# A change to a kernel

A Trainium2 kernel in raw Bass. Each change is traced through the code before it is run; then its result is given, and at the end why.

## The inputs

From the reference program:

~~~python
D_MODEL = 1024
BATCH = 1
SEQ = 512
DEPTH = 1
EPS = 1e-6
SSM_EXPAND = 2
D_INNER = SSM_EXPAND * D_MODEL
SSM_HEAD_DIM = 64
N_SSM_HEADS = D_INNER // SSM_HEAD_DIM
N_SSM_GROUPS = 4
D_STATE = 128
SSM_CONV = 4
SSM_CHUNK = 128
CONV_DIM = D_INNER + 2 * N_SSM_GROUPS * D_STATE
D_SC = D_MODEL
SC_CONV = 3
N_ATT_HEADS = 16
ATT_HEAD_DIM = 64
ATT_V_DIM = 64
Q_LORA = 384
KV_LORA = 256
N_IDX_HEADS = 8
D_IDX = 64
TOPK_MAX = 256
Q_BLOCK = 128
ATT_SCALE = ATT_HEAD_DIM ** -0.5
IDX_SCALE = (N_IDX_HEADS * D_IDX) ** -0.5
N_EXPERT_GROUPS = 4
EXPERTS_PER_GROUP = 4
N_EXPERTS = N_EXPERT_GROUPS * EXPERTS_PER_GROUP
D_EXPERT = 512
TOP_K_EXPERTS = 2
SPLIT_SIZES = (D_INNER, CONV_DIM, N_SSM_HEADS,
               D_SC, D_SC, D_SC,
               Q_LORA, KV_LORA, D_IDX, N_IDX_HEADS,
               D_MODEL, D_MODEL, D_MODEL)
SPLIT_POINTS = tuple(int(v) for v in np.cumsum(SPLIT_SIZES)[:-1])
N_IN = int(sum(SPLIT_SIZES))
F32 = jnp.float32
~~~

The reference program's inputs, by name, type and shape:

~~~text
x: float32 [1, 512, 1024]
norm1_g: float32 [1, 1024]
w_in: float32 [1, 1024, 12008]
ssm_conv_w: float32 [1, 4, 3072]
ssm_conv_b: float32 [1, 3072]
ssm_dt_bias: float32 [1, 32]
ssm_a_log: float32 [1, 32]
ssm_d: float32 [1, 32]
ssm_norm_g: float32 [1, 2048]
ssm_w_out: float32 [1, 2048, 1024]
sc_conv_w: float32 [1, 3, 1024]
sc_w_out: float32 [1, 1024, 1024]
att_q_norm_g: float32 [1, 384]
att_kv_norm_g: float32 [1, 256]
idx_k_norm_g: float32 [1, 64]
att_w_uq: float32 [1, 384, 16, 64]
idx_w_q: float32 [1, 384, 8, 64]
att_w_uk: float32 [1, 16, 64, 256]
att_w_uv: float32 [1, 16, 256, 64]
att_w_out: float32 [1, 1024, 1024]
mix_w_out: float32 [1, 1024, 1024]
norm2_g: float32 [1, 1024]
moe_w_group: float32 [1, 1024, 4]
moe_b_group: float32 [1, 4]
moe_w_expert: float32 [1, 1024, 16]
moe_b_expert: float32 [1, 16]
moe_w_gate: float32 [1, 16, 1024, 512]
moe_w_up: float32 [1, 16, 1024, 512]
moe_w_down: float32 [1, 16, 512, 1024]
final_norm_g: float32 [1024]
~~~

## The kernel

This version passes the check below. Parts that the changes do not touch are left out, as marked.

~~~python
from contextlib import ExitStack
import numpy as np
# ... lines 3 to 8 stand in the diff
P = 128
D = 1024
S = 512
KT = D // P
TT = S // P
EPS = 1e-6
D_INNER = 2048
# ... lines 16 to 22 left out
QT = Q_LORA // P
KV_LORA = 256
RT = KV_LORA // P
D_IDX = 64
# ... lines 27 to 33 left out
UNSEEN = -1e38
TAKEN = -3e38
EXPERTS = 16
# ... lines 37 to 42 stand in the diff
C_SC = C_KG + 1
C_CONV = C_SC + KT * SC_TAPS
C_NG = C_CONV + GROUPS * 6 * (TAPS + 1)
C_G2 = C_NG + D_INNER // P
NCOL = C_G2 + KT
# ... lines 48 to 52 left out
NROW = R_RB + EG + EXPERTS
class Marks:
    def __init__(self, eng, sem):
        self.eng, self.sem, self.n, self.base = eng, sem, 0, 0
    def mark(self, ins):
        ins.then_inc(self.sem, 1)
        self.n += 1
    def settle(self):
        self.eng.wait_ge(self.sem, self.base + self.n)
    def loop(self, i, per):
        self.before, self.per = self.n, per
        self.base, self.n = i * per + self.n, 0
    def end(self, reps):
        assert self.n == self.per, (self.n, self.per)
        self.base, self.n = 0, self.before + reps * self.per
def build(nc, t, debug=None):
    with ExitStack() as ctx:
        def sb(name, shape):
            return ctx.enter_context(nc.sbuf_tensor(name, shape, F32))
        sems = {}
        def sem(name):
            if name not in sems:
                sems[name] = ctx.enter_context(nc.semaphore(name))
            return sems[name]
        hT = sb("hT", [P, KT, S])
        gatedT = sb("gatedT", [P, KT, S])
        oT = sb("oT", [P, KT, S])
        WA = sb("WA", [P, 4096])
        WB = sb("WB", [P, 4096])
        WC = sb("WC", [P, 4096])
        WD = sb("WD", [P, 4096])
        arena = sb("arena", [P, 21504])
        cols = sb("cols", [P, NCOL])
        rows = sb("rows", [P, NROW])
        ident = sb("ident", [P, P])
        tri_le = sb("tri_le", [P, P])
        tri_gt = sb("tri_gt", [P, P])
        ones = sb("ones", [P, P])
        small = sb("small", [P, 256])
        dt_sb = sb("dt_sb", [P, TT, SSM_HEADS])
# ... lines 93 to 98 stand in the diff
            if len(shape) == 2:
                ap = ap.rearrange("p (a b) -> p a b", a=shape[0])
            if len(shape) == 3:
                ap = ap.rearrange("p (a b c) -> p a b c", a=shape[0], b=shape[1])
            return ap, at + n
        cqT, at = part(0, QT, S)
        kvn, at = part(at, TT, KV_LORA)
        kvnT, at = part(at, RT, S)
        kidxT, at = part(at, S)
        bias, at_att = part(at, P * (1 + 2 + 3 + 4))
        BIAS_AT = [0, P, 3 * P, 6 * P]
        x_sb, at = part(at_att, TT, D)
        kvraw, at = part(at, TT, KVC)
        qraw, at = part(at, TT, Q_LORA)
        kdup, at = part(at, TT, 2 * D_IDX)
        qiT, at = part(at, 4, S)
        relu, at = part(at, 2, S)
        sc_u, at = part(at, S + SC_TAPS - 1)
        sc_v, at = part(at, S)
        sc_w, at = part(at, S)
        assert at <= 21504
        qlatT, at = part(at_att, HQ * RT, S)
        probs, at = part(at, 4, S)
        PT, at = part(at, 2, TT, HQ * P)
# ... lines 123 to 128 left out
        ynT, at_local = part(0, D_INNER // P, S)
        xsT, at = part(at_local, 6, S)
        conv, at = part(at, 2, S)
        xdt, at = part(at, TT, S)
        xend, at = part(at, 2, S)
        y, at = part(at, TT, S)
        decay, at = part(at, 2, 4, P)
        da_tri, at = part(at, 2, 4, P)
        mix_m, at = part(at, 4, 4, P)
# ... lines 138 to 146 left out
        mergedT, at = part(at_local, KT, S)
        sig, at = part(at, 3, S)
        branch, at = part(at, 2, S)
        x2, at_moe = part(at, TT, D)
        w_merge = WA[:].rearrange("p (k n) -> p k n", k=32)
        w_gates = WB[:, 0:3072].rearrange("p (k j n) -> p k j n", k=KT, j=3)
# ... lines 153 to 170 stand in the diff
        wa_kv = WA[:, 0:KT * KVC].rearrange("p (k n) -> p k n", k=KT)
        wb_q = WB[:, 0:KT * Q_LORA].rearrange("p (k n) -> p k n", k=KT)
        wc_dt = WC[:, 0:KT * SSM_HEADS].rearrange("p (k n) -> p k n", k=KT)
        wd_idx = WD[:, 0:QT * 512].rearrange("p (k n) -> p k n", k=QT)
        w_sc = [w[:, 0:KT * 3 * P].rearrange("p (k j n) -> p k j n", k=KT, j=3) for w in (WA, WB)]
        ms = small[:, 0:4]
        rstd = small[:, 4:8]
        ms2 = small[:, 8:20]
        rstd2 = small[:, 20:32]
        m8 = small[:, 32:40]
        widx = small[:, 40:72].rearrange("p (t h) -> p t h", t=TT)
        powm = small[:, 72:84]
# ... lines 183 to 186 left out
        m16 = small[:, 100:104]
        r16 = small[:, 104:108]
# ... lines 189 to 191 left out
        def _(sp):
            sp.dma_start(x_sb, t["x"].rearrange("t p d -> p t d")).then_inc(sem("x_loaded"), 16)
            sp.dma_start(cols[:], t["cols"]).then_inc(sem("params_loaded"), 16)
            sp.dma_start(rows[:], t["rows"].broadcast_to([P, NROW])).then_inc(sem("params_loaded"), 16)
# ... lines 196 to 217 left out
            def load_group(g, first=False):
                if not first:
                    sp.wait_ge(sem("conv_in"), g * 6 - 2)
                sp.dma_start(WA[:], t["w_ssm_x"][g]).then_inc(sem("w_ssm_x_loaded"), 16)
                if not first:
                    sp.wait_ge(sem("conv_in"), g * 6)
                sp.dma_start(WB[:, 0:2048], t["w_ssm_bc"][g]).then_inc(sem("w_ssm_bc_loaded"), 16)
# ... lines 225 to 228 left out
                sp.dma_start(WC[:], t["w_z"][g]).then_inc(sem("w_z_loaded"), 16)
# ... lines 230 to 234 left out
            sp.dma_start(WA[:], t["w_merge"][0]).then_inc(sem("w_merge_loaded"), 16)
            sp.dma_start(WB[:, 0:3072], t["w_gates"][0]).then_inc(sem("w_gates_loaded"), 16)
            sp.wait_ge(sem("pair_done"), 12 * GROUPS - 8)
# ... lines 238 to 264 stand in the diff
            sp.wait_ge(sem("out_stored"), 16 * TT)
            if debug:
                debug(sp, sem, dict(oT=oT, ynT=ynT, x2=x2, hT=hT, cqT=cqT, kvn=kvn, kvnT=kvnT, kidxT=kidxT, bias=bias, gatedT=gatedT, dt_sb=dt_sb, ex_sb=ex_sb))
        @block.gpsimd
        def _(pool):
            def tri(ap, op, base, mult, step):
# ... lines 271 to 276 stand in the diff
            tri(ident[:], ALU.is_equal, 0, 1, -1)
            tri(tri_le[:], ALU.is_ge, 0, -1, 1)
            tri(tri_gt[:], ALU.is_gt, 0, 1, -1)
            pool.memset(bias[:, 0:P], 0.0).then_inc(sem("bias_zero"), 1)
            pool.wait_ge(sem("bias_zero"), 1)
            pool.affine_select(out=bias[:, 0:P], in_=bias[:, 0:P], compare_op=ALU.is_ge, fill=-BIG, base=0,
# ... lines 283 to 290 stand in the diff
                pool.affine_select(out=dg, in_=dg, compare_op=ALU.is_ge, fill=UNSEEN, base=0,
                                   pattern=[[-1, P]], channel_multiplier=1).then_inc(sem("score_hidden"), 1)
            own = Marks(pool, sem("pool_sc"))
            for u in range(2):
                pool.sem_inc(sem(f"sc_gated{u}"), 1)
            with pool.Fori(0, KT // 2) as i:
                own.loop(i, 2 * 7)
                for u in range(2):
# ... lines 299 to 314 left out
                    pool.tensor_copy(gatedT[:, 2 * i + u, :], sc_w).then_inc(sem(f"sc_gated{u}"), 1)
                own.end(KT // 2)
            with pool.Fori(0, GROUPS) as g:
# ... lines 318 to 324 left out
                for c in range(TT):
                    if c < TT - 1:
# ... lines 327 to 329 left out
                        ex = ex_sb[:, 1, c, bass.ds(g * GH, GH)].unsqueeze(2).to_broadcast([P, GH, HEAD])
                        pool.tensor_tensor(heads(xend[:, c % 2]), heads(xdt[:, c]), ex, ALU.mult).then_inc(sem("xend_ready"), 1)
                        triangle(2 * c + 2)
# ... lines 333 to 342 stand in the diff
            for k in range(KT):
                if k == 0:
# ... lines 345 to 348 left out
            for n, (w, cn, ready) in enumerate((
                    (wa_kv, KVC, "w_kv_loaded"), (wb_q, Q_LORA, "w_q_loaded"), (wc_dt, SSM_HEADS, "w_dt_loaded"))):
                pe.wait_ge(sem(ready), 16)
# ... lines 352 to 363 left out
            for j in range(QT + RT + 1):
# ... lines 365 to 367 left out
                for c in range(TT):
                    src = (qraw[:, c, j * P:(j + 1) * P] if j < QT else
# ... lines 370 to 386 left out
            for b in range(1, TT):
                for h in range(IDX_HEADS):
                    if n >= 2:
                        pe.wait_ge(sem("dots_taken"), n - 1)
                    half = slice(64 * (h % 2), 64 * (h % 2) + 64)
# ... lines 392 to 405 left out
            with pe.Fori(0, TT) as hg:
# ... lines 407 to 409 left out
                def half(h):
# ... lines 411 to 470 left out
                        pe.wait_ge(sem("y_taken"), g * 4 + j + 1)
# ... lines 472 to 531 left out
            pe.wait_ge(sem("y_taken"), 4 * GROUPS + 4)
            for u in range(2):
                pe.wait_ge(sem(f"sc_gated{u}"), KT // 2 + 1)
            with pe.Fori(0, KT) as n:
# ... lines 536 to 542 left out
                for j in range(3):
# ... lines 544 to 546 left out
                    ins.then_inc(sem("gate_done"), 1)
            pe.wait_ge(sem("w_mix_loaded"), 32)
            pe.wait_ge(sem("merged"), KT + 1)
            for b in range(8):
                c, half = b // 2, b % 2
# ... lines 552 to 554 left out
            pe.wait_ge(sem("h2_ready"), TT)
# ... lines 556 to 560 left out
            pe.wait_ge(sem("w_router_loaded"), 16)
            for c in range(TT):
                for k in range(KT):
# ... lines 564 to 588 stand in the diff
            for k in range(KT):
                act.wait_ge(sem("x_turned"), k + 1)
                act.activation(hT[:, k, :], psum[k][:], ACT.Copy, scale=cols[:, C_G1 + k:C_G1 + k + 1]).then_inc(sem("hT_ready"), 1)
            for c in range(TT):
                act.wait_ge(sem("kq_projected"), c + 1)
                act.activation(kvraw[:, c, :], psum[c][:, 0:KVC], ACT.Copy).then_inc(sem("kv_taken"), 1)
            for c in range(TT):
                act.wait_ge(sem("kq_projected"), TT + c + 1)
                act.activation(qraw[:, c, :], psum[4 + c][:, 0:Q_LORA], ACT.Copy).then_inc(sem("q_taken"), 1)
            act.wait_ge(sem("dtabs_ready"), 1)
            act.activation(da_sb[:], da_sb[:], ACT.Exp, scale=-1.0).then_inc(sem("dtexp_ready"), 1)
            act.activation(rows[:, R_ALOG:R_ALOG + SSM_HEADS], rows[:, R_ALOG:R_ALOG + SSM_HEADS], ACT.Exp).then_inc(sem("dtexp_ready"), 1)
            for j in range(QT + RT + 1):
                act.wait_ge(sem("latents_turned"), j + 1)
                src = psum[4 + j % 4][:]
# ... lines 604 to 668 left out
            act.sem_inc(sem("y_taken"), 4)
# ... lines 670 to 673 left out
            with act.Fori(0, GROUPS) as g:
                for j in range(6):
                    act.wait_ge(sem("conv_out"), g * 6 + j + 1)
                    act.activation(xsT[:, j, :], conv[:, j % 2], ACT.Silu,
                                   bias=cols[:, bass.ds(C_CONV + TAPS + g * 30 + j * 5, 1)]).then_inc(sem("conv_ready"), 1)
                for c in range(TT):
                    act.wait_ge(sem("pair_done"), g * 12 + c + 1)
                    act.activation(sz[:, c, :], psum[6 + c % 2][:], ACT.Silu).then_inc(sem("pair_taken"), 1)
                act.wait_ge(sem("b_turned"), g + 1)
                act.activation(b_tok, psum[4][:], ACT.Copy).then_inc(sem("btok_ready"), 1)
# ... lines 684 to 687 left out
                for j in range(4):
                    act.wait_ge(sem("y_turned"), g * 4 + j + 1)
                    act.activation(ynT[:, bass.ds(g * 4 + j, 1), :].rearrange("p o s -> p (o s)"), psum[j][:], ACT.Copy,
                                   scale=cols[:, bass.ds(C_NG + g * 4 + j, 1)]).then_inc(sem("y_taken"), 1)
            act.sem_inc(sem("gate_taken"), 3)
            with act.Fori(0, KT) as n:
                for j in range(3):
                    act.wait_ge(sem("gate_done"), n * 3 + j + 1)
                    act.wait_ge(sem("branch_taken"), n * 3 + j + 1)
                    act.activation(sig[:, j, :], psum[3 + j][:], ACT.Sigmoid).then_inc(sem("gate_taken"), 1)
            for k in range(KT):
                act.wait_ge(sem("h2_turned"), k + 1)
                act.activation(h2T[:, k, :], psum[k][:], ACT.Copy, scale=cols[:, C_G2 + k:C_G2 + k + 1]).then_inc(sem("h2T_ready"), 1)
            act.wait_ge(sem("rt_in"), 1)
# ... lines 702 to 715 stand in the diff
                own.settle()
            dve.tensor_scalar(ms, ms, 1.0 / D, EPS, ALU.mult, ALU.add).then_inc(sem("ms_ready"), 1)
            dve.wait_ge(sem("rstd_ready"), 1)
            for c in range(TT):
                dve.tensor_scalar(x_sb[:, c, :], x_sb[:, c, :], rstd[:, c:c + 1], None, ALU.mult).then_inc(sem("xn_ready"), 1)
# ... lines 721 to 729 left out
            for c in range(TT):
                own.mark(dve.tensor_tensor_reduce(sq[:, 0:Q_LORA], qraw[:, c, :], qraw[:, c, :], 1.0, 0.0, ALU.mult, ALU.add, ms2[:, c:c + 1]))
# ... lines 732 to 738 stand in the diff
                dve.wait_ge(sem("kq_projected"), 2 * TT + c + 1)
                own.mark(dve.tensor_tensor(dt_sb[:, c, :], psum[c][:, 0:SSM_HEADS], dtb, ALU.add))
            own.settle()
# ... lines 742 to 748 stand in the diff
                                                  in1=rows[:, R_KVG:R_KVG + KV_LORA], op0=ALU.mult, op1=ALU.mult))
                for u in range(2):
                    own.mark(dve.tensor_scalar(kdup[:, c, u * D_IDX:(u + 1) * D_IDX], kvraw[:, c, KV_LORA:KV_LORA + D_IDX],
                                               rstd2[:, 8 + c:9 + c], None, ALU.mult))
            own.settle()
            dve.tensor_scalar(widx, kvraw[:, :, KV_LORA + D_IDX:KVC], IDX_SCALE, None, ALU.mult).then_inc(sem("latents_scaled"), 3)
# ... lines 755 to 807 left out
            with dve.Fori(0, TT) as hg:
                def largest(s):
# ... lines 810 to 813 left out
                    dve.tensor_tensor_reduce(probs[:, s % 4, 0:n], psum[2 + s % 2][:, 0:n], bias[:, BIAS_AT[b]:BIAS_AT[b] + n],
                                             1.0, TAKEN, ALU.add, ALU.max, pmax[:, s % 4:s % 4 + 1]).then_inc(sem("logits_taken"), 1)
                    dve.wait_ge(sem("logits_taken"), hg * 16 + s + 1 + 2)
                    dve.tensor_scalar(nmax[:, s % 4:s % 4 + 1], pmax[:, s % 4:s % 4 + 1], -ATT_SCALE, None, ALU.mult).then_inc(sem("max_ready"), 1)
                def divide(s):
                    n = (s // HQ + 1) * P
                    dve.wait_ge(sem("exp_done"), hg * 16 + s + 1)
                    dve.reciprocal(pinv[:, s % 4:s % 4 + 1], psums[:, s % 4:s % 4 + 1]).then_inc(sem("pinv_ready"), 1)
                    dve.wait_ge(sem("pinv_ready"), hg * 16 + s + 1)
                    pr = probs[:, s % 4, 0:n]
                    dve.tensor_scalar(pr, pr, pinv[:, s % 4:s % 4 + 1], None, ALU.mult).then_inc(sem("probs_ready"), 1)
                def take_olat(b):
                    for r in range(RT):
                        dve.wait_ge(sem("olat_done"), hg * 8 + 2 * b + r + 1)
# ... lines 828 to 835 left out
                take_olat(TT - 1)
            dve.wait_ge(sem("head_done"), 14 * TT)
# ... lines 838 to 844 stand in the diff
                    w = [cols[:, bass.ds(C_CONV + k + g * 30 + j * 5, 1)] for k in range(TAPS)]
                    a, src = conv[:, j % 2], psum[j][:]
# ... lines 847 to 867 left out
                for c in range(TT):
# ... lines 869 to 872 left out
                    if c < TT - 1:
# ... lines 874 to 876 left out
                        else:
# ... lines 878 to 881 left out
                            dve.tensor_tensor(state, state, psum[5][:], ALU.add).then_inc(sem("state_ready"), 1)
# ... lines 883 to 896 left out
                dve.tensor_scalar(m16, m16, 1.0 / 512, EPS, ALU.mult, ALU.add).then_inc(sem("yms_ready"), 1)
                dve.wait_ge(sem("yrstd_ready"), g + 1)
                for c in range(TT):
                    dve.tensor_scalar(y[:, c], y[:, c], r16[:, c:c + 1], None, ALU.mult).then_inc(sem("yn_ready"), 1)
                own.end(GROUPS)
# ... lines 902 to 908 stand in the diff
                for j in range(3):
                    dve.wait_ge(sem("branch_done"), n * 3 + j + 1)
# ... lines 911 to 913 left out
                    if j == 1:
                        own.mark(dve.tensor_tensor(branch[:, 0], branch[:, 0], branch[:, 1], ALU.add))
                        own.settle()
                    if j == 2:
# ... lines 918 to 925 stand in the diff
                a = x2[:, c, half * 512:(half + 1) * 512]
                own.mark(dve.tensor_tensor(a, a, psum[b][:], ALU.add))
            own.settle()
            def mean_squares(name):
                for c in range(TT):
# ... lines 931 to 938 stand in the diff
                own.mark(ins)
                own.settle()
            def b4(ap, inner):
                return ap.unsqueeze(len(ap.shape)).to_broadcast(list(ap.shape) + [inner])
# ... lines 943 to 948 left out
            def r4(j):
                return rsc[:, j, 0:TT * 4].rearrange("p (c g) -> p c g", c=TT)
# ... lines 951 to 957 stand in the diff
            dve.wait_ge(sem("logits_out"), 1)
            do(dve.tensor_copy(glog, logits[:, :, 0:EG]))
            do(dve.tensor_reduce(gmax, glog, AX_X, ALU.max))
            dve.tensor_tensor(gx, glog, b4(gmax, 4), ALU.subtract).then_inc(sem("rt_in"), 1)
# ... lines 962 to 970 left out
            dve.tensor_tensor(rsc[:, 10, 0:TT], l2, l1, ALU.subtract).then_inc(sem("rt_in"), 1)
            dve.wait_ge(sem("rt_exp"), 2)
            do(dve.tensor_reduce(pg, r4(2), AX_X, ALU.add))
            do(dve.tensor_scalar(g1, rsc[:, 10, 0:TT], 1.0, None, ALU.add))
# ... lines 975 to 1001 stand in the diff
                                         op0=ALU.mult, op1=ALU.mult).then_inc(sem("out_ready"), 1)
def heads(ap):
# ... lines 1004 to 1013 left out
    at = np.cumsum([0] + sizes)
# ... lines 1015 to 1065 left out
~~~

## The check

Each version is built for the chip and then run in the instruction-level simulator with its race detector on. The run must end, and the outputs must be finite and agree with the reference within bounds. A version can fail by a data race, a semaphore race, a deadlock, NaN or inf, wrong values, a read of memory that it has not written, or a refusal by the build. The simulator fills memory that was never written with NaN and refuses most reads of bytes that still belong to an earlier tile.

## Change 1, to the kernel above

~~~diff
--- before.py
+++ after.py
@@ -3,6 +3,8 @@
 import concourse.bass as bass
 from concourse import mybir
 F32 = mybir.dt.float32
+U32 = mybir.dt.uint32
+I32 = mybir.dt.int32
 ALU = mybir.AluOpType
 ACT = mybir.ActivationFunctionType
 AX_X = mybir.AxisListType.X
@@ -37,6 +39,8 @@
 EG = 4
 F_EXP = 512
 FT = F_EXP // P
+EXTRA = 7
+TILES = EXPERTS + EXTRA
 C_G1 = 0
 C_QG = C_G1 + KT
 C_KG = C_QG + QT
@@ -93,6 +97,13 @@
         da_sb = sb("da_sb", [P, TT, SSM_HEADS])
         ex_sb = sb("ex_sb", [P, 3, TT, SSM_HEADS])
         psum = [ctx.enter_context(nc.psum_tensor(f"bank{b}", [P, 512], F32)) for b in range(8)]
+        h2_dram = nc.dram_tensor("h2_dram", (S, D), F32, kind="Internal").ap()
+        y_dram = nc.dram_tensor("y_dram", (TILES * P, D), F32, kind="Internal").ap()
+        token_of = ctx.enter_context(nc.sbuf_tensor("token_of", [P, 24], U32))
+        slot_of = ctx.enter_context(nc.sbuf_tensor("slot_of", [P, 2, TT], U32))
+        extra_of = ctx.enter_context(nc.sbuf_tensor("extra_of", [P, 8], I32))
+        place_now = ctx.enter_context(nc.sbuf_tensor("place_now", [P, 1], U32))
+        iota_i = ctx.enter_context(nc.sbuf_tensor("iota_i", [P, P + TT], I32))
         def part(at, *shape):
             n = int(np.prod(shape))
             ap = arena[:, at:at + n]
@@ -153,18 +164,33 @@
         w_mix = [w[:].rearrange("p (k n) -> p k n", k=KT) for w in (WC, WD)]
         h2, at = part(0, TT, D)
         h2T = hT
-        hidT, at = part(at, FT, S)
-        sg, at = part(at, 2, S)
-        assert at <= at_local
+        f_flat, o_flat = (b[:].rearrange("p k s -> p (k s)") for b in (gatedT, oT))
+        w_exp = [[w.rearrange("p (k n) -> p k n", k=k) for w, k in zip(ws, (KT, KT, FT))]
+                 for ws in ((WA[:], WB[:], WC[:]), (f_flat, o_flat, arena[:, 4096:8192]))]
+        gath, at = part(at_local, 2, D)
+        hgT, at = part(at, 2, KT, P)
+        sg, at = part(at, F_EXP)
+        hid, at = part(at, F_EXP)
+        hidT, at = part(at, FT, P)
+        yt, at = part(at, D)
+        assert at <= at_moe - TT * D
+        pick = arena[:, at_local:at_local + 4 * D].rearrange("p (u m d) -> p u m d", u=2, m=2)
         w_router = WD[:, 0:KT * (EG + EXPERTS)].rearrange("p (k n) -> p k n", k=KT)
         final_g = WD[:, 1024:1024 + D]
-        w_gate = WA[:].rearrange("p (k n) -> p k n", k=KT)
-        w_up = WB[:].rearrange("p (k n) -> p k n", k=KT)
-        w_down = WC[:].rearrange("p (k n) -> p k n", k=FT)
         NR = EG + EXPERTS
         rt = at_moe
         logits, rt = part(rt, TT, NR)
-        rsc, rt = part(rt, 24, TT * EXPERTS)
+        rsc, rt = part(rt, 22, TT * EXPERTS)
+        first, second, chosen, place, ahead, beyond, big = (rsc[:, j, :].rearrange("p (c e) -> p c e", c=TT) for j in (1, 2, 19, 20, 21, 8, 9))
+        count, extras, upto = (rsc[:, 18, 16 * j:16 * j + 16] for j in range(3))
+        tile_at, place_at = (rsc[:, 4, 8 * j:8 * j + 8].rearrange("p (m c) -> p m c", m=2) for j in range(2))
+        extra_at = rsc[:, 4, 16:24]
+        iota_row, rt = part(rt, P)
+        one_extra, rt = part(rt, EXTRA, EXPERTS)
+        token_id, rt = part(rt, TT)
+        at_one = 2048
+        one_hot = WD[:, at_one:at_one + 8 * P].rearrange("p (a j) -> p a j", a=8)
+        tile_hot = WD[:, at_one + 8 * P:at_one + 8 * P + 8 * 24].rearrange("p (a j) -> p a j", a=8)
         assert rt <= 21504
         sc_in = oT[:].rearrange("p k s -> p (k s)")[:, 0:6 * S].rearrange("p (a b c) -> p a b c", a=2, b=3)
         sq = WD[:, 3072:4096]
@@ -238,27 +264,60 @@
             sp.dma_start(WC[:], t["w_mix"][0]).then_inc(sem("w_mix_loaded"), 16)
             sp.wait_ge(sem("y_taken"), 4 * GROUPS + 4)
             sp.dma_start(WD[:], t["w_mix"][1]).then_inc(sem("w_mix_loaded"), 16)
-            sp.dma_start(x2, t["x"].rearrange("t p d -> p t d")).then_inc(sem("x2_loaded"), 16)
+            sp.dma_start(x2, t["x"].rearrange("t p d -> p t d")).then_inc(sem("x_loaded"), 16)
             with sp.Fori(1, KT) as n:
                 sp.wait_ge(sem("branch_done"), n * 3)
                 sp.dma_start(WA[:], t["w_merge"][n]).then_inc(sem("w_merge_loaded"), 16)
                 sp.wait_ge(sem("gate_done"), n * 3)
                 sp.dma_start(WB[:, 0:3072], t["w_gates"][n]).then_inc(sem("w_gates_loaded"), 16)
+            def flat(ap):
+                return ap.rearrange("p k n -> p (k n)")
             sp.wait_ge(sem("branch_done"), KT * 3)
-            sp.dma_start(WA[:], t["w_gate"][0]).then_inc(sem("w_gate_loaded"), 16)
+            sp.dma_start(WA[:], t["w_gate"][0]).then_inc(sem("w_gate0_loaded"), 16)
+            sp.dma_start(flat(w_exp[1][0]), t["w_gate"][1]).then_inc(sem("w_gate1_loaded"), 16)
             sp.wait_ge(sem("gate_done"), KT * 3)
-            sp.dma_start(WB[:], t["w_up"][0]).then_inc(sem("w_up_loaded"), 16)
+            sp.dma_start(WB[:], t["w_up"][0]).then_inc(sem("w_up0_loaded"), 16)
+            sp.dma_start(flat(w_exp[1][1]), t["w_up"][1]).then_inc(sem("w_up1_loaded"), 16)
+            sp.dma_start(flat(w_exp[1][2]), t["w_down"][1]).then_inc(sem("w_down1_loaded"), 16)
             sp.wait_ge(sem("mix_done"), 8)
-            sp.dma_start(WC[:], t["w_down"][0]).then_inc(sem("w_down_loaded"), 16)
+            sp.dma_start(WC[:], t["w_down"][0]).then_inc(sem("w_down0_loaded"), 16)
             sp.dma_start(WD[:, 0:KT * (EG + EXPERTS)], t["w_router"]).then_inc(sem("w_router_loaded"), 16)
-            sp.dma_start(WD[:, 1024:1024 + D], t["final_g"].broadcast_to([P, D])).then_inc(sem("final_g_loaded"), 16)
-            with sp.Fori(1, EXPERTS) as e:
-                sp.wait_ge(sem("gate_up_done"), e * 8 - 1)
-                sp.dma_start(WA[:], t["w_gate"][e]).then_inc(sem("w_gate_loaded"), 16)
-                sp.wait_ge(sem("gate_up_done"), e * 8)
-                sp.dma_start(WB[:], t["w_up"][e]).then_inc(sem("w_up_loaded"), 16)
-                sp.wait_ge(sem("down_done"), e * 8)
-                sp.dma_start(WC[:], t["w_down"][e]).then_inc(sem("w_down_loaded"), 16)
+            sp.dma_start(final_g, t["final_g"].broadcast_to([P, D])).then_inc(sem("final_g_loaded"), 16)
+            sp.wait_ge(sem("h2_ready"), TT)
+            sp.dma_start(h2_dram.rearrange("(c p) d -> p c d", p=P), h2).then_inc(sem("h2_stored"), 16)
+            for at_row, n in ((EXPERTS, TT), (EXPERTS + TT, EXTRA - TT)):
+                sp.dma_start(y_dram[at_row * P:(at_row + n) * P, :].rearrange("(c p) d -> p c d", p=P), h2[:, 0:n, :]).then_inc(sem("rows_filled"), 16)
+            sp.wait_ge(sem("rows_filled"), 32)
+            sp.sem_inc(sem("e_y_stored"), 16)
+            sp.sem_inc(sem("x_y_stored"), 16)
+            def reload(T, u):
+                sp.wait_ge(sem("e_gate_done"), T + 1)
+                sp.dma_start(flat(w_exp[u][0]), t["w_gate"][T + 2]).then_inc(sem(f"w_gate{u}_loaded"), 16)
+                sp.wait_ge(sem("e_up_done"), T + 1)
+                sp.dma_start(flat(w_exp[u][1]), t["w_up"][T + 2]).then_inc(sem(f"w_up{u}_loaded"), 16)
+                sp.wait_ge(sem("e_down_done"), 2 * T + 2)
+                sp.dma_start(flat(w_exp[u][2]), t["w_down"][T + 2]).then_inc(sem(f"w_down{u}_loaded"), 16)
+            def store_rows(T, slot, pre):
+                sp.wait_ge(sem(pre + "y_taken"), 2 * T + 2 + 2)
+                sp.dma_start(y_dram[bass.ds(slot * P, P), :], yt).then_inc(sem(pre + "y_stored"), 16)
+            with sp.Fori(0, EXPERTS // 2 - 1) as i:
+                for u in range(2):
+                    reload(2 * i + u, u)
+                    store_rows(2 * i + u, 2 * i + u, "e_")
+            for T in (EXPERTS - 2, EXPERTS - 1):
+                store_rows(T, T, "e_")
+            sp.wait_ge(sem("planned"), 1)
+            n_extra = sp.value_load(extra_of[0:1, 7:8], min_val=0, max_val=EXTRA)
+            with sp.Fori(0, EXTRA) as x:
+                with sp.If(x < n_extra):
+                    e = sp.value_load(extra_of[0:1, bass.ds(x, 1)], min_val=0, max_val=EXPERTS - 1)
+                    sp.wait_ge(sem("x_y_stored"), x * 16 + 16)
+                    for w, b in zip(("w_gate", "w_up", "w_down"), w_exp[0]):
+                        sp.dma_start(flat(b), t[w][bass.ds(e, 1)].rearrange("o p n -> p (o n)")).then_inc(sem("x_w_loaded"), 16)
+                    store_rows(x, x + EXPERTS, "x_")
+            sp.wait_ge(sem("e_y_stored"), EXPERTS * 16 + 16)
+            sp.wait_ge(sem("x_y_stored"), n_extra * 16 + 16)
+            sp.sem_inc(sem("rows_stored"), 1)
             for c in range(TT):
                 sp.wait_ge(sem("out_ready"), c + 1)
                 sp.dma_start(t["out"][c], x2[:, c, :]).then_inc(sem("out_stored"), 16)
@@ -271,6 +330,8 @@
                 pool.affine_select(out=ap, in_=ones[:], compare_op=op, fill=0.0, base=base,
                                    pattern=[[step, P]], channel_multiplier=mult).then_inc(sem("consts_ready"), 1)
             pool.memset(ones[:], 1.0).then_inc(sem("ones_ready"), 1)
+            pool.iota(iota_i[:, 0:P], pattern=[[1, P]], base=0, channel_multiplier=0).then_inc(sem("iota_ready"), 1)
+            pool.iota(iota_i[:, P:], pattern=[[P, TT]], base=0, channel_multiplier=1).then_inc(sem("iota_ready"), 1)
             pool.memset(powm, -0.5).then_inc(sem("ones_ready"), 1)
             pool.memset(sc_u, 0.0).then_inc(sem("ones_ready"), 1)
             pool.wait_ge(sem("ones_ready"), 3)
@@ -283,8 +344,8 @@
                                pattern=[[-1, P]], channel_multiplier=1).then_inc(sem("consts_ready"), 1)
             pool.wait_ge(sem("ms_ready"), 1)
             pool.tensor_tensor(rstd, ms, powm[:, 0:4], ALU.pow).then_inc(sem("rstd_ready"), 1)
-            pool.wait_ge(sem("ms2_ready"), 1)
-            pool.tensor_tensor(rstd2, ms2, powm[:, 0:12], ALU.pow).then_inc(sem("rstd2_ready"), 1)
+            pool.wait_ge(sem("ms_ready"), 2)
+            pool.tensor_tensor(rstd2, ms2, powm[:, 0:12], ALU.pow).then_inc(sem("rstd_ready"), 1)
             for b in range(1, TT):
                 pool.wait_ge(sem("score_ready"), b)
                 dg = bias[:, BIAS_AT[b] + b * P:BIAS_AT[b] + (b + 1) * P]
@@ -333,10 +394,40 @@
                         triangle(2 * c + 3)
                 pool.wait_ge(sem("yms_ready"), g + 1)
                 pool.tensor_tensor(r16, m16, powm[:, 0:4], ALU.pow).then_inc(sem("yrstd_ready"), 1)
-            pool.wait_ge(sem("ms3_ready"), 1)
-            pool.tensor_tensor(rstd, ms, powm[:, 0:4], ALU.pow).then_inc(sem("rstd3_ready"), 1)
-            pool.wait_ge(sem("ms4_ready"), 1)
-            pool.tensor_tensor(rstd, ms, powm[:, 0:4], ALU.pow).then_inc(sem("rstd4_ready"), 1)
+            pool.wait_ge(sem("ms_ready"), 3)
+            pool.tensor_tensor(rstd, ms, powm[:, 0:4], ALU.pow).then_inc(sem("rstd_ready"), 1)
+            pool.wait_ge(sem("planned"), 1)
+            pool.wait_ge(sem("h2_stored"), 16)
+            for T in range(EXPERTS + 1):
+                if T >= 2:
+                    pool.wait_ge(sem("e_hg_turned"), T - 1)
+                pool.indirect_dma_start(out=gath[:, T % 2, :], out_offset=None, in_=h2_dram,
+                                        in_offset=bass.IndirectOffsetOnAxis(ap=token_of[:, T:T + 1], axis=0)
+                                        ).then_inc(sem(f"e_hg{T % 2}_loaded"), 16)
+            pool.wait_ge(sem("e_hg_turned"), EXPERTS + 1)
+            pool.sem_inc(sem("place_ready"), 1)
+            n_extra = pool.value_load(extra_of[0:1, 7:8], min_val=0, max_val=EXTRA)
+            with pool.Fori(0, EXTRA) as x:
+                with pool.If(x < n_extra):
+                    pool.wait_ge(sem("x_hg_turned"), x + 1)
+                    pool.tensor_tensor(r16, r16, r16, ALU.add)
+                    pool.tensor_copy(place_now[:], token_of[:, bass.ds(x + EXPERTS, 1)]).then_inc(sem("place_ready"), 1)
+                    pool.wait_ge(sem("place_ready"), x + 2)
+                    pool.tensor_tensor(m16, m16, m16, ALU.add)
+                    pool.indirect_dma_start(out=gath[:, 0, :], out_offset=None, in_=h2_dram,
+                                            in_offset=bass.IndirectOffsetOnAxis(ap=place_now[:, 0:1], axis=0)
+                                            ).then_inc(sem("x_hg0_loaded"), 16)
+            pool.wait_ge(sem("rows_stored"), 1)
+            pool.wait_ge(sem("e_hgT_ready"), EXPERTS + 2)
+            for c in range(TT):
+                if c >= 2:
+                    pool.wait_ge(sem("rows_added"), 2 * c - 2)
+                for m in range(2):
+                    pool.indirect_dma_start(out=pick[:, c % 2, m, :], out_offset=None, in_=y_dram,
+                                            in_offset=bass.IndirectOffsetOnAxis(ap=slot_of[:, m, c:c + 1], axis=0)
+                                            ).then_inc(sem(f"rows{c % 2}_loaded"), 16)
+            pool.wait_ge(sem("ms_ready"), 4)
+            pool.tensor_tensor(rstd, ms, powm[:, 0:4], ALU.pow).then_inc(sem("rstd_ready"), 1)
         @block.tensor
         def _(pe):
             pe.wait_ge(sem("consts_ready"), 3)
@@ -564,25 +655,60 @@
                     ins = pe.matmul(psum[7][:, c * NR:(c + 1) * NR], h2T[:, k, c * P:(c + 1) * P], w_router[:, k, :],
                                     start=k == 0, stop=k == KT - 1)
             ins.then_inc(sem("routed"), 1)
-            pe.wait_ge(sem("logits_out"), 1)
-            with pe.Fori(0, EXPERTS) as e:
+            pe.wait_ge(sem("chosen"), 1)
+            for c in range(TT):
+                for d in range(c + 1):
+                    pe.matmul(psum[4][:, c * EXPERTS:(c + 1) * EXPERTS], (tri_le if d == c else ones)[:], chosen[:, d, :],
+                              start=d == 0, stop=d == c)
+            for c in range(TT):
+                ins = pe.matmul(psum[4][:, TT * EXPERTS:(TT + 1) * EXPERTS], ones[:], chosen[:, c, :], start=c == 0, stop=c == TT - 1)
+            ins.then_inc(sem("counted"), 1)
+            pe.wait_ge(sem("one_hot_ready"), 8)
+            for a in range(8):
+                ins = pe.matmul(psum[5][:, 0:24], one_hot[:, a, :], tile_hot[:, a, :], start=a == 0, stop=a == 7)
+            ins.then_inc(sem("placed"), 1)
+            def turn_tokens(T, u, loaded, pre):
+                pe.wait_ge(sem(f"{pre}hg{u}_loaded"), loaded)
+                pe.wait_ge(sem(pre + "hgT_ready"), T + 1)
+                for k in range(KT):
+                    ins = pe.transpose(psum[2 + k // 4][:, k % 4 * P:(k % 4 + 1) * P], gath[:, u, k * P:(k + 1) * P], ident[:])
+                ins.then_inc(sem(pre + "hg_turned"), 1)
+            def expert_tile(T, u, pre, loads, between):
+                pe.wait_ge(sem(pre + "hgT_ready"), T + 2)
+                for j, name in enumerate(("gate", "up")):
+                    pe.wait_ge(sem(loads[j][0]), loads[j][1])
+                    pe.wait_ge(sem(pre + ("sg_ready", "hid_ready")[j]), T + 1)
+                    for k in range(KT):
+                        ins = pe.matmul(psum[j][:], hgT[:, u, k, :], w_exp[u][j][:, k, :], start=k == 0, stop=k == KT - 1)
+                    ins.then_inc(sem(f"{pre}{name}_done"), 1)
+                between()
+                pe.wait_ge(sem(pre + "hid_ready"), T + 2)
+                pe.wait_ge(sem(pre + "hidT_ready"), T + 1)
                 for f in range(FT):
-                    for j, (w, ready) in enumerate(((w_gate, "w_gate_loaded"), (w_up, "w_up_loaded"))):
-                        if f == 0:
-                            pe.wait_ge(sem(ready), e * 16 + 16)
-                        pe.wait_ge(sem("hid_ready"), e * 4 + f + 1)
-                        for k in range(KT):
-                            ins = pe.matmul(psum[2 * j + f % 2][:], w[:, k, f * P:(f + 1) * P], h2T[:, k, :], start=k == 0, stop=k == KT - 1)
-                        ins.then_inc(sem("gate_up_done"), 1)
-                pe.wait_ge(sem("w_down_loaded"), e * 16 + 16)
-                pe.wait_ge(sem("hid_ready"), e * 4 + 4 + 2)
-                for b in range(8):
-                    c, half = b // 2, b % 2
-                    pe.wait_ge(sem("down_taken"), e * 8 + b + 1)
+                    ins = pe.transpose(psum[4][:, f * P:(f + 1) * P], hid[:, f * P:(f + 1) * P], ident[:])
+                ins.then_inc(sem(pre + "hid_turned"), 1)
+                pe.wait_ge(sem(pre + "hidT_ready"), T + 2)
+                pe.wait_ge(sem(loads[2][0]), loads[2][1])
+                for half in range(2):
+                    pe.wait_ge(sem(pre + "y_taken"), 2 * T + half + 1)
                     for f in range(FT):
-                        ins = pe.matmul(psum[4 + b % 4][:], hidT[:, f, c * P:(c + 1) * P], w_down[:, f, half * 512:(half + 1) * 512],
+                        ins = pe.matmul(psum[5 + half][:], hidT[:, f, :], w_exp[u][2][:, f, half * 512:(half + 1) * 512],
                                         start=f == 0, stop=f == FT - 1)
-                    ins.then_inc(sem("down_done"), 1)
+                    ins.then_inc(sem(pre + "down_done"), 1)
+            pe.wait_ge(sem("planned"), 1)
+            turn_tokens(0, 0, 16, "e_")
+            with pe.Fori(0, EXPERTS // 2) as i:
+                for u in range(2):
+                    T = 2 * i + u
+                    expert_tile(T, u, "e_", [(f"w_{w}{u}_loaded", i * 16 + 16) for w in ("gate", "up", "down")],
+                                lambda: turn_tokens(T + 1, 1 - u, i * 16 + 16 + 16 * u, "e_"))
+            pe.wait_ge(sem("e_hgT_ready"), EXPERTS + 2)
+            pe.wait_ge(sem("e_y_taken"), 2 * EXPERTS + 2)
+            n_extra = pe.value_load(extra_of[0:1, 7:8], min_val=0, max_val=EXTRA)
+            with pe.Fori(0, EXTRA) as x:
+                with pe.If(x < n_extra):
+                    turn_tokens(x, 0, x * 16 + 16, "x_")
+                    expert_tile(x, 0, "x_", [("x_w_loaded", x * 48 + 48)] * 3, lambda: None)
         @block.scalar
         def _(act):
             act.wait_ge(sem("params_loaded"), 32)
@@ -702,14 +828,32 @@
             act.activation(rsc[:, 2, 0:16], rsc[:, 1, 0:16], ACT.Exp).then_inc(sem("rt_exp"), 1)
             act.wait_ge(sem("rt_in"), 2)
             act.activation(rsc[:, 10, 0:4], rsc[:, 10, 0:4], ACT.Exp).then_inc(sem("rt_exp"), 1)
-            with act.Fori(0, EXPERTS) as e:
-                for f in range(FT):
-                    act.wait_ge(sem("gate_up_done"), e * 8 + 2 * f + 1)
-                    act.wait_ge(sem("hid_ready"), e * 4 + f + 1)
-                    act.activation(sg[:, f % 2, :], psum[f % 2][:], ACT.Silu).then_inc(sem("sg_ready"), 1)
+            def expert_tile(T, pre):
+                act.wait_ge(sem(pre + "gate_done"), T + 1)
+                act.wait_ge(sem(pre + "hid_ready"), T + 1)
+                act.activation(sg, psum[0][:], ACT.Silu).then_inc(sem(pre + "sg_ready"), 1)
+                act.wait_ge(sem(pre + "hid_turned"), T + 1)
+                act.activation(hidT.rearrange("p f j -> p (f j)"), psum[4][:], ACT.Copy).then_inc(sem(pre + "hidT_ready"), 1)
+                for half in range(2):
+                    act.wait_ge(sem(pre + "down_done"), 2 * T + half + 1)
+                    if half == 0:
+                        act.wait_ge(sem(pre + "y_stored"), T * 16 + 16)
+                    act.activation(yt[:, half * 512:(half + 1) * 512], psum[5 + half][:], ACT.Copy).then_inc(sem(pre + "y_taken"), 1)
+            act.wait_ge(sem("planned"), 1)
+            for pre in ("e_", "x_"):
+                act.sem_inc(sem(pre + "sg_ready"), 1)
+                act.sem_inc(sem(pre + "hidT_ready"), 1)
+                act.sem_inc(sem(pre + "y_taken"), 2)
+            with act.Fori(0, EXPERTS) as T:
+                expert_tile(T, "e_")
+            act.wait_ge(sem("e_y_stored"), EXPERTS * 16 + 16)
+            n_extra = act.value_load(extra_of[0:1, 7:8], min_val=0, max_val=EXTRA)
+            with act.Fori(0, EXTRA) as x:
+                with act.If(x < n_extra):
+                    expert_tile(x, "x_")
         @block.vector
         def _(dve):
-            own = Marks(dve, sem("dve_pre"))
+            own = Marks(dve, sem("dve_own"))
             dve.wait_ge(sem("x_loaded"), 16)
             for c in range(TT):
                 own.mark(dve.tensor_tensor_reduce(sq, x_sb[:, c, :], x_sb[:, c, :], 1.0, 0.0, ALU.mult, ALU.add, ms[:, c:c + 1]))
@@ -732,7 +876,7 @@
                 own.settle()
             own.mark(dve.tensor_scalar(ms2[:, 0:4], ms2[:, 0:4], 1.0 / Q_LORA, EPS, ALU.mult, ALU.add))
             own.mark(dve.tensor_scalar(ms2[:, 4:8], ms2[:, 4:8], 1.0 / KV_LORA, EPS, ALU.mult, ALU.add))
-            dve.tensor_scalar(ms2[:, 8:12], ms2[:, 8:12], 1.0 / D_IDX, EPS, ALU.mult, ALU.add).then_inc(sem("ms2_ready"), 1)
+            dve.tensor_scalar(ms2[:, 8:12], ms2[:, 8:12], 1.0 / D_IDX, EPS, ALU.mult, ALU.add).then_inc(sem("ms_ready"), 1)
             own.settle()
             dtb = rows[:, R_DTB:R_DTB + SSM_HEADS]
             for c in range(TT):
@@ -742,7 +886,7 @@
             own.mark(dve.tensor_scalar(da_sb[:], dt_sb[:], -1.0, None, ALU.mult))
             own.settle()
             dve.tensor_tensor(da_sb[:], da_sb[:], dt_sb[:], ALU.max).then_inc(sem("dtabs_ready"), 1)
-            dve.wait_ge(sem("rstd2_ready"), 1)
+            dve.wait_ge(sem("rstd_ready"), 2)
             for c in range(TT):
                 own.mark(dve.tensor_scalar(qraw[:, c, :], qraw[:, c, :], rstd2[:, c:c + 1], None, ALU.mult))
                 own.mark(dve.scalar_tensor_tensor(out=kvn[:, c, :], in0=kvraw[:, c, 0:KV_LORA], scalar=rstd2[:, 4 + c:5 + c],
@@ -838,7 +982,6 @@
             dve.sem_inc(sem("cb_ready"), 1)
             dve.sem_inc(sem("m_ready"), 2)
             dve.sem_inc(sem("off_taken"), 1)
-            own = Marks(dve, sem("dve_ssd"))
             with dve.Fori(0, GROUPS) as g:
                 own.loop(i=g, per=6 * 3 + 3 * TT + 3 + 2)
                 for j in range(6):
@@ -902,7 +1045,6 @@
             dve.wait_ge(sem("y_taken"), 4 * GROUPS + 4)
             dve.sem_inc(sem("branch_taken"), 3)
             dve.sem_inc(sem("merged"), 1)
-            own = Marks(dve, sem("dve_merge"))
             with dve.Fori(0, KT) as n:
                 own.loop(n, 1)
                 dve.wait_ge(sem("merged"), n + 1)
@@ -918,8 +1060,7 @@
                         dve.tensor_tensor(mergedT[:, bass.ds(n, 1), :].rearrange("p o s -> p (o s)"), branch[:, 0], branch[:, 1],
                                           ALU.add).then_inc(sem("merged"), 1)
                 own.end(KT)
-            own = Marks(dve, sem("dve_post"))
-            dve.wait_ge(sem("x2_loaded"), 16)
+            dve.wait_ge(sem("x_loaded"), 32)
             for b in range(8):
                 c, half = b // 2, b % 2
                 dve.wait_ge(sem("mix_done"), b + 1)
@@ -931,8 +1072,8 @@
                     own.mark(dve.tensor_tensor_reduce(h2[:, c, :], x2[:, c, :], x2[:, c, :], 1.0, 0.0, ALU.mult, ALU.add, ms[:, c:c + 1]))
                 own.settle()
                 dve.tensor_scalar(ms, ms, 1.0 / D, EPS, ALU.mult, ALU.add).then_inc(sem(name), 1)
-            mean_squares("ms3_ready")
-            dve.wait_ge(sem("rstd3_ready"), 1)
+            mean_squares("ms_ready")
+            dve.wait_ge(sem("rstd_ready"), 3)
             for c in range(TT):
                 dve.tensor_scalar(h2[:, c, :], x2[:, c, :], rstd[:, c:c + 1], None, ALU.mult).then_inc(sem("h2_ready"), 1)
             def do(ins):
@@ -951,7 +1092,6 @@
             r1, gmax, l1, l2, pg, g1, g2 = (rsc[:, 11 + j, 0:TT] for j in range(7))
             glog, ohg, t4, ing, oh1, oh2, gx, t4b = (r4(j) for j in (0, 3, 4, 5, 6, 7, 1, 8))
             big16 = rsc[:, 18, :].rearrange("p (c j g) -> p c j g", c=TT, j=4)
-            comb = rsc[:, 19, :].rearrange("p (c e) -> p c e", c=TT)
             dve.wait_ge(sem("routed"), 1)
             dve.tensor_tensor(logits, psum[7][:, 0:TT * NR].rearrange("p (c n) -> p c n", c=TT),
                               rows[:, R_RB:R_RB + NR].unsqueeze(1).to_broadcast([P, TT, NR]), ALU.add).then_inc(sem("logits_out"), 1)
@@ -975,27 +1115,89 @@
             do(dve.tensor_tensor(g1, g1, pg, ALU.mult))
             do(dve.reciprocal(g1, g1))
             do(dve.tensor_tensor(g2, g1, rsc[:, 10, 0:TT], ALU.mult))
-            do(dve.tensor_tensor(oh1, oh1, b4(g1, 4), ALU.mult))
-            do(dve.tensor_tensor(oh2, oh2, b4(g2, 4), ALU.mult))
-            do(dve.tensor_tensor(oh1, oh1, oh2, ALU.add))
-            for j in range(4):
-                do(dve.tensor_tensor(comb[:, :, 4 * j:4 * j + 4], oh1, b4(ohg[:, :, j], 4), ALU.mult))
-            dve.sem_inc(sem("hid_ready"), 2)
-            dve.sem_inc(sem("down_taken"), 4)
-            with dve.Fori(0, EXPERTS) as e:
-                for f in range(FT):
-                    dve.wait_ge(sem("gate_up_done"), e * 8 + 2 * f + 2)
-                    dve.wait_ge(sem("sg_ready"), e * 4 + f + 1)
-                    dve.tensor_tensor(hidT[:, f, :], sg[:, f % 2, :], psum[2 + f % 2][:], ALU.mult).then_inc(sem("hid_ready"), 1)
-                for b in range(8):
-                    c, half = b // 2, b % 2
-                    a = x2[:, c, half * 512:(half + 1) * 512]
-                    dve.wait_ge(sem("down_done"), e * 8 + b + 1)
-                    dve.scalar_tensor_tensor(out=a, in0=psum[4 + b % 4][:], scalar=comb[:, c, bass.ds(e, 1)], in1=a,
-                                             op0=ALU.mult, op1=ALU.add).then_inc(sem("down_taken"), 1)
-            dve.wait_ge(sem("down_taken"), 8 * EXPERTS + 4)
-            mean_squares("ms4_ready")
-            dve.wait_ge(sem("rstd4_ready"), 1)
+            for m, oh in ((first, oh1), (second, oh2)):
+                for j in range(4):
+                    own.mark(dve.tensor_tensor(m[:, :, 4 * j:4 * j + 4], oh, b4(ohg[:, :, j], 4), ALU.mult))
+            own.settle()
+            dve.tensor_tensor(chosen, first, second, ALU.add).then_inc(sem("chosen"), 1)
+            dve.wait_ge(sem("iota_ready"), 2)
+            own.mark(dve.tensor_copy(iota_row, iota_i[:, 0:P]))
+            own.mark(dve.tensor_copy(token_id, iota_i[:, P:]))
+            own.settle()
+            dve.wait_ge(sem("counted"), 1)
+            own.mark(dve.tensor_scalar(place, psum[4][:, 0:TT * EXPERTS].rearrange("p (c e) -> p c e", c=TT), -1.0, None, ALU.add))
+            do(dve.tensor_copy(count, psum[4][:, TT * EXPERTS:(TT + 1) * EXPERTS]))
+            own.mark(dve.tensor_scalar(ahead, place, float(P), None, ALU.is_ge))
+            do(dve.tensor_scalar(extras, count, float(P), None, ALU.is_gt))
+            own.mark(dve.tensor_scalar(beyond, ahead, 1.0, None, ALU.mult))
+            for j in (2, 3):
+                own.mark(dve.scalar_tensor_tensor(out=ahead, in0=place, scalar=float(j * P), in1=ahead, op0=ALU.is_ge, op1=ALU.add))
+                do(dve.scalar_tensor_tensor(out=extras, in0=count, scalar=float(j * P), in1=extras, op0=ALU.is_gt, op1=ALU.add))
+            do(dve.tensor_tensor_scan(upto, ones[:, 0:EXPERTS], extras, 0.0, ALU.mult, ALU.add))
+            own.mark(dve.scalar_tensor_tensor(out=extras, in0=upto, scalar=EXPERTS - 1.0, in1=extras, op0=ALU.add, op1=ALU.subtract))
+            own.mark(dve.scalar_tensor_tensor(out=place, in0=ahead, scalar=-float(P), in1=place, op0=ALU.mult, op1=ALU.add))
+            own.settle()
+            do(dve.tensor_tensor(extras, extras, iota_row[:, 0:EXPERTS], ALU.subtract))
+            def over_tokens(ap):
+                return ap.unsqueeze(1).to_broadcast([P, TT, EXPERTS])
+            do(dve.tensor_tensor(beyond, beyond, over_tokens(extras), ALU.mult))
+            do(dve.tensor_tensor(ahead, ahead, beyond, ALU.add))
+            do(dve.tensor_tensor(ahead, ahead, over_tokens(iota_row[:, 0:EXPERTS]), ALU.add))
+            for j, m in enumerate((first, second)):
+                for src, out in ((ahead, tile_at), (place, place_at)):
+                    do(dve.tensor_tensor(big, m, src, ALU.mult))
+                    do(dve.tensor_reduce(out[:, j, :], big, AX_X, ALU.add))
+            for j in range(2):
+                for c in range(TT):
+                    own.mark(dve.tensor_scalar(tile_hot[:, 4 * j + c, :], iota_row[:, 0:24], tile_at[:, j, c:c + 1], token_id[:, c:c + 1],
+                                               ALU.is_equal, ALU.mult))
+                    own.settle()
+                    dve.tensor_scalar(one_hot[:, 4 * j + c, :], iota_row, place_at[:, j, c:c + 1], None,
+                                      ALU.is_equal).then_inc(sem("one_hot_ready"), 1)
+            own.mark(dve.scalar_tensor_tensor(out=slot_of[:], in0=tile_at, scalar=float(P), in1=place_at, op0=ALU.mult, op1=ALU.add))
+            xe = one_extra
+            do(dve.tensor_tensor(xe, upto.unsqueeze(1).to_broadcast([P, EXTRA, EXPERTS]),
+                                 iota_row[:, 0:EXTRA].unsqueeze(2).to_broadcast([P, EXTRA, EXPERTS]), ALU.is_le))
+            do(dve.tensor_reduce(extra_at[:, 0:EXTRA], xe, AX_X, ALU.add))
+            own.mark(dve.tensor_copy(extra_of[:, 0:EXTRA], extra_at[:, 0:EXTRA]))
+            own.mark(dve.tensor_copy(extra_of[:, 7:8], upto[:, EXPERTS - 1:EXPERTS]))
+            own.settle()
+            dve.wait_ge(sem("placed"), 1)
+            dve.tensor_copy(token_of[:], psum[5][:, 0:24]).then_inc(sem("planned"), 1)
+            for pre in ("e_", "x_"):
+                dve.sem_inc(sem(pre + "hgT_ready"), 1)
+                dve.sem_inc(sem(pre + "hid_ready"), 1)
+            dve.sem_inc(sem("x_hg_turned"), 1)
+            def take_tokens(T, u, pre, credit=0):
+                dve.wait_ge(sem(pre + "hg_turned"), T + 1 + credit)
+                for b in range(2):
+                    gain = cols[:, C_G2 + 4 * b:C_G2 + 4 * b + 4].unsqueeze(2).to_broadcast([P, 4, P])
+                    ins = dve.tensor_tensor(hgT[:, u, 4 * b:4 * b + 4, :], psum[2 + b][:].rearrange("p (k j) -> p k j", k=4), gain, ALU.mult)
+                ins.then_inc(sem(pre + "hgT_ready"), 1)
+            def hidden(T, pre):
+                dve.wait_ge(sem(pre + "up_done"), T + 1)
+                dve.wait_ge(sem(pre + "sg_ready"), T + 2)
+                dve.tensor_tensor(hid, sg, psum[1][:], ALU.mult).then_inc(sem(pre + "hid_ready"), 1)
+            take_tokens(0, 0, "e_")
+            with dve.Fori(0, EXPERTS // 2) as i:
+                for u in range(2):
+                    hidden(2 * i + u, "e_")
+                    take_tokens(2 * i + u + 1, 1 - u, "e_")
+            n_extra = dve.value_load(extra_of[0:1, 7:8], min_val=0, max_val=EXTRA)
+            with dve.Fori(0, EXTRA) as x:
+                with dve.If(x < n_extra):
+                    take_tokens(x, 0, "x_", credit=1)
+                    hidden(x, "x_")
+            for c in range(TT):
+                dve.wait_ge(sem(f"rows{c % 2}_loaded"), 32 * (c // 2) + 32)
+                for m, share in ((0, g1), (1, g2)):
+                    if c + m:
+                        dve.wait_ge(sem("rows_added"), 2 * c + m)
+                    dve.scalar_tensor_tensor(out=x2[:, c, :], in0=pick[:, c % 2, m, :], scalar=share[:, c:c + 1], in1=x2[:, c, :],
+                                             op0=ALU.mult, op1=ALU.add).then_inc(sem("rows_added"), 1)
+            dve.wait_ge(sem("rows_added"), 2 * TT)
+            mean_squares("ms_ready")
+            dve.wait_ge(sem("rstd_ready"), 4)
             dve.wait_ge(sem("final_g_loaded"), 16)
             for c in range(TT):
                 dve.scalar_tensor_tensor(out=x2[:, c, :], in0=x2[:, c, :], scalar=rstd[:, c:c + 1], in1=final_g,
~~~

### Trace

1. Hunks in order.
   - Dtypes U32 and I32; EXTRA = 7, TILES = 23.
   - DRAM `h2_dram`, `y_dram`; SBUF `token_of`, `slot_of`, `extra_of`, `place_now`, `iota_i`.
   - Arena: `gath`, `hgT`, `sg`, `hid`, `hidT`, `yt`, `pick`; second weight set in gatedT, oT and arena 4096:8192; `rsc` 24 to 22 rows; `one_hot`, `tile_hot` in WD.
   - SP: per-buffer weight semaphores, row stores, an extra-tile loop under `If`.
   - Pool: two iotas, shared `ms_ready`/`rstd_ready`, gathers, extra loop, final picks.
   - PE: counting in psum[4], placing in psum[5], expert tiles in psum[0..6].
   - ACT: `expert_tile`. DVE: one `Marks`, the plan, `take_tokens`, `hidden`, weighted adds.

2. Space. The new SBUF tensors take 96 + 32 + 32 + 4 + 528 = 692 bytes per partition, a small growth; NROW's parts are left out. Arena: at_local = 8192, x2 = 14848..18944. gath 8192..10240, hgT to 12288, sg 12800, hid 13312, hidT 13824, yt 14848, equal to the asserted bound. From 18944: logits 19024, rsc 20432, iota_row 20560, one_extra 20672, token_id 20676, below 21504. WD: router 0..160, final_g 1024..2048, one_hot 2048..3072, tile_hot to 3264. No live overlap.

3. Weight buffers. gatedT is loaded after `branch_done` 24; oT and arena 4096:8192 (upper half of ynT) after `gate_done` 24 as well. The branch matmuls that read them are finished. h2 fills 0..4096 only.

4. Shared semaphores. `ms_ready` reaches 1, 2, 3, 4 and DVE waits for `rstd_ready`'s answer to each before it raises the next, so no count is met early. `x_loaded` 32 needs the x2 load, issued after `y_taken`. For one `Marks`, `loop` sets base = i*per + n and `end` restores before + reps*per, so counts carry across both loops.

5. rsc aliases. first/second take rows 1 and 2, whose exp input and output are consumed before g1 exists. tile_at/place_at take row 4 (t4), beyond row 8 (t4b), counts row 18 (big16): all dead. g1 and g2 are rows 16 and 17, untouched. Highest row is 21 of 22.

6. Plan arithmetic. tri_le[p,j] is 1 for p <= j, so psum[4] holds inclusive counts; minus 1 is the place. Each group in that bank completes before the next `start`, so cleared bits lose nothing. ahead = k in 0..3; extras becomes exclusive + 15 - e. For k = 0 the tile is e; for k >= 1 it is k + exclusive + 15 = 16 + exclusive + (k-1). place loses 128k before ahead is altered. The scan with ones gives the running sum. Extras: 128K + m <= 1024 with m >= 1 gives K <= 7, equal to EXTRA. The count of upto <= x is the expert of extra x. Empty slots gather token 0, which was written.

7. Could DVE read its own result too soon in the plan? `ahead` is settled by the next `do` before `beyond` reads it; j = 3 reads the ahead of j = 2 after that step's `do`. The write of ahead at j = 2 follows the unsettled read by `beyond`, a write after read on one queue that the Trainium skill's VectorE page calls strict FIFO, with the next operation starting behind the drain. Its stale-read warning concerns read after write. `tile_hot[last]` is settled before the eighth `one_hot_ready`.

8. Gathers. Pool fills gath[T%2] for T = 0..16, waiting `e_hg_turned` T-1 from T = 2. PE turns T+1 at i*16+16+16u: i = 0, u = 0 wants 16 on buffer 1; u = 1 wants 32 on buffer 0; i = 7, u = 1 wants 144 = 9 loads, and T = 16 is the ninth. Total turned is 17 = EXPERTS + 1.

9. Expert loop, T = 0. Credits: sg_ready 1, hidT_ready 1, y_taken 2 (ACT), hgT_ready 1, hid_ready 1 (DVE). PE gate/up wait 1; turn 1 waits hgT_ready 2, met by take 0; hid_ready 2 is met by hidden 0. ACT waits y_stored 16, SP's credit. T = 7: down half 0 waits y_taken 15 = 2 + 12 + 1, tile 6's first half. The store waits 18 = 2 + 16. T = 15: the store waits 34, and ACT waits y_stored 256 = 16 + 15*16. No cycle: SP's reload of T needs down_done of T, whose weights are already in.

10. take_tokens raises only after its second instruction. Is the first covered? Same-queue FIFO order covers it; the ms2 code likewise has Pool read ms2[0:8] behind only the third write's increment. PE reuses hgT[u] only behind the turn that follows matmuls T-1. psum[0..4] reuse is held by sg_ready, hid_ready, hgT_ready and hidT_ready at T+1.

11. Reloads. SP loads T+2 for T = 0..13 after that buffer's reads; eight loads per buffer give PE's last 7*16+16 = 128.

12. Extra loop. x = 0: Pool waits x_hg_turned 1 (DVE credit), copies to place_now, waits place_ready 2 = credit + copy, gathers to gath[0]. PE waits x_hg0_loaded 16, raises x_hg_turned to 2; DVE waits 2. x = 6 wants 7 and 8. The three weight DMAs share x_w_loaded, but PE waits for all 48 per trip. At entry ACT holds for e_y_stored 272, PE for e_hgT_ready 18 and e_y_taken 34. The idle adds on r16 and m16 touch dead data, and the place_ready wait separates one trip's write from the next read. All engines skip the same trips, since extra_of is settled before `planned`.

13. Final picks overlay gath and hgT (8192..12288). With n_extra = 0, could take 16 still be writing hgT? Pool waits e_hgT_ready 18, credit plus 17 takes. PE's last reads lie behind e_y_stored 272. rows0_loaded 32 then 64 match two gathers per c; reuse at c = 2 and 3 waits rows_added 2 and 4. y_dram rows 0..2047 are stored, 2048..2943 are filled from h2 and waited on before any store credit. mean_squares overwrites h2 after those reads.

14. Operands: GpSimd touches no PSUM, each DVE instruction has at most one PSUM tensor, both scalars of tile_hot are fp32, matmul outputs are one bank, and indices stay below 512 and 2944. g2 gain is applied per k in take_tokens, since h2_dram holds rows without it.

15. Forecast: no fault survives. The riskiest new access is `pick` over `hgT`, closed by `pool.wait_ge(sem("e_hgT_ready"), EXPERTS + 2)` together with `rows_stored`. The remaining doubt is the dynamic loads and `If` blocks at build, and the unsettled write after read in step 7. A pass is expected.

Verdict before the run: it passes the check (chance of passing: 80 in 100).

### Result

The version passed the check.

## Why change 1 passed

A near version failed with a data race:

~~~text
RaceCondition: Single-core race (core 0)
WRITE(arena) without proper synchronization with prior op WRITE(arena) which is DVE instruction #1123, but this WRITE is only synchronized with DVE instructions through #1122. The current op is SDMA packets on SWDGE queue 0 (qPoolDynamic) engines 0,1,2,3,4,5,6,7,8,9,10,11,12,13,14,15 (#19 on engine 0).
Prior Instruction I-4249 : DVE TensorTensor wait:S[e_hg_turned]>=R[DVE_tmp_4244] out=[dt.float32@arena_set+10240:[[21504, 128], [1, 512]]] in=[dt.float32@bank2_set:[[512, 128], [1, 512]], dt.float32@cols_set+172:[[180, 128], [1, 4], [0, 128]]] op=AluOpType.mult 
[cut]
~~~

From that version to this one:

~~~diff
--- before.py
+++ after.py
@@ -286,4 +286,7 @@
             sp.wait_ge(sem("h2_ready"), TT)
             sp.dma_start(h2_dram.rearrange("(c p) d -> p c d", p=P), h2).then_inc(sem("h2_stored"), 16)
+            for at_row, n in ((EXPERTS, TT), (EXPERTS + TT, EXTRA - TT)):
+                sp.dma_start(y_dram[at_row * P:(at_row + n) * P, :].rearrange("(c p) d -> p c d", p=P), h2[:, 0:n, :]).then_inc(sem("rows_filled"), 16)
+            sp.wait_ge(sem("rows_filled"), 32)
             sp.sem_inc(sem("e_y_stored"), 16)
             sp.sem_inc(sem("x_y_stored"), 16)
@@ -313,6 +316,6 @@
                         sp.dma_start(flat(b), t[w][bass.ds(e, 1)].rearrange("o p n -> p (o n)")).then_inc(sem("x_w_loaded"), 16)
                     store_rows(x, x + EXPERTS, "x_")
-                    sp.wait_ge(sem("x_y_stored"), x * 16 + 32)
             sp.wait_ge(sem("e_y_stored"), EXPERTS * 16 + 16)
+            sp.wait_ge(sem("x_y_stored"), n_extra * 16 + 16)
             sp.sem_inc(sem("rows_stored"), 1)
             for c in range(TT):
@@ -416,4 +419,5 @@
                                             ).then_inc(sem("x_hg0_loaded"), 16)
             pool.wait_ge(sem("rows_stored"), 1)
+            pool.wait_ge(sem("e_hgT_ready"), EXPERTS + 2)
             for c in range(TT):
                 if c >= 2:
@@ -699,4 +703,6 @@
                     expert_tile(T, u, "e_", [(f"w_{w}{u}_loaded", i * 16 + 16) for w in ("gate", "up", "down")],
                                 lambda: turn_tokens(T + 1, 1 - u, i * 16 + 16 + 16 * u, "e_"))
+            pe.wait_ge(sem("e_hgT_ready"), EXPERTS + 2)
+            pe.wait_ge(sem("e_y_taken"), 2 * EXPERTS + 2)
             n_extra = pe.value_load(extra_of[0:1, 7:8], min_val=0, max_val=EXTRA)
             with pe.Fori(0, EXTRA) as x:
~~~

The weakest place is Pool's final gather into `pick`, which overlays floats 8192 to 12288 and so covers both `gath` and `hgT` (10240 to 12288). DVE's last `take_tokens` in the expert loop takes tile 16 into `hgT[0]`. No matmul reads that take, since the extra loop gathers and takes its tiles again. When there are no extra tiles, no later DVE work in the chain covers it either.

`rows_stored` follows `e_y_stored` at 272. That chain runs back through the row stores, ACT and PE to `hidden` of tile 15. In DVE's order `hidden` stands just before the take of tile 16, so the chain does not reach that take.

The near version lacked `pool.wait_ge(sem("e_hgT_ready"), EXPERTS + 2)`. Its message names DVE #1123, a TensorTensor writing 512 floats at `arena_set+10240` with gain at column 172. That is the first half of a take into `hgT[0]`. The register-valued wait places it in a loop, and the DMA was ordered only through #1122, likely `hidden`. The DMA is likely the gather for c = 1, m = 0, since `pick[:, 1, 0]` starts at 10240.

In the passing version 18 is one credit plus 17 takes, so the wait orders every take before the first pick. The deciding rule comes from the message and the code: a DMA that overwrites what another engine wrote needs a semaphore chain that includes the last writer, and one ending an instruction earlier is not enough.

The trace in hindsight. The forecast was right. Step 13 decided it: it asked whether take 16 could still write `hgT`, and closed that with the count of 18.

Step 7 cites the VectorE page for "strict FIFO"; that wording stands in the TensorE and PSUM pages. Its "next operation starting behind the drain" is too broad, because the VectorE page adds that a next op that is not held starts earlier.

Step 10's "PE reuses `hgT[u]`" is false: DVE writes `hgT` and PE only reads it.

The pass settles for the checker the build doubt over dynamic loads and `If` blocks, and the write after read of `ahead`. It settles neither ordering on a chip, which was not run. The other recounted numbers hold.

To carry over. When a DMA reuses a buffer that a pipelined loop fills one tile ahead, check that the DMA waits on the fill's own semaphore, or on a semaphore chain that includes the last writer, through the final, unconsumed tile. A chain from the last consumed tile can end one instruction too early.
